# A change to a kernel

A Trainium2 kernel in raw Bass. Each change is traced through the code before it is run; then its result is given, and at the end why.

## The inputs

From the reference program:

~~~python
D_MODEL = 1024
BATCH = 1
SEQ = 512
DEPTH = 2
DA_HEADS = 4
DA_QK_DIM = 64
DA_V_DIM = 2 * DA_QK_DIM
DA_QK_WIDTH = DA_HEADS * 2 * DA_QK_DIM
DA_WIDTH = DA_HEADS * DA_V_DIM
ROPE_THETA = 500000.0
ROT_DIM = DA_QK_DIM // 4
Q_BLOCK = 128
HG_HEADS = 4
HG_K_DIM = 128
HG_V_DIM = 128
HG_K_WIDTH = HG_HEADS * HG_K_DIM
HG_V_WIDTH = HG_HEADS * HG_V_DIM
HG_CHUNK = 64
FFN_HIDDEN = -(-8 * D_MODEL // (3 * 256)) * 256
NORM_EPS = 1e-6
IN_SIZES = (DA_QK_WIDTH, DA_QK_WIDTH, DA_WIDTH,
            HG_K_WIDTH, HG_K_WIDTH, HG_K_WIDTH, HG_V_WIDTH, HG_V_WIDTH,
            D_MODEL, D_MODEL)
IN_WIDTH = sum(IN_SIZES)
D_MIX = D_MODEL
HEAD_DIM = 64
D_SC = D_MIX // 4
D_ATT = D_MIX // 2
D_CC = D_MIX // 4
N_Q_HEADS = D_ATT // HEAD_DIM
N_KV_HEADS = 2
GQA_GROUP = N_Q_HEADS // N_KV_HEADS
SC_WIDTH = 3
CC_WIDTH = 31
WINDOW = 128
BLOCK = 128
ROPE_THETA_2 = 10000.0
D_FF = 2816
LN_EPS = 1e-5
ALPHA = (2.0 * DEPTH) ** 0.25
BETA = (8.0 * DEPTH) ** -0.25
def setup_inputs(seed=0):
    out = dict(first_inputs(seed))
    for name, value in second_inputs(seed + 1).items():
        if name != "x":
            out[name + "_2"] = value
    return out
def setup_inputs(seed=0):
    import zlib
    import numpy as np
    out = dict(_drawn_inputs(seed))
    spreads = {}
    factors = {'da_norm': 4.342,
     'hg_norm': 6.102,
     'ffn_norm': 2.739,
     'attn_sink_2': 8.0,
     'cc_conv_b_2': 8.0,
     'cc_ln_g_2': 8.0,
     'cc_ln_b_2': 8.0}
    for name, (base, spread) in spreads.items():
        noise = np.random.default_rng([zlib.crc32(name.encode()), seed]).standard_normal(out[name].shape)
        drawn = base * np.exp(spread * noise) if base else spread * noise
        out[name] = __import__('jax').numpy.asarray(drawn.astype(out[name].dtype))
    for name, factor in factors.items():
        out[name] = (out[name] * factor).astype(out[name].dtype)
    return out
~~~

## The kernel

This version passes the check below. Parts that the changes do not touch are left out, as marked.

~~~python
import itertools
import math
from contextlib import ExitStack
import numpy as np
import concourse.bass as bass
from concourse import mybir
F32 = mybir.dt.float32
F32R = mybir.dt.float32r
U8 = mybir.dt.uint8
I32 = mybir.dt.int32
ALU = mybir.AluOpType
ACT = mybir.ActivationFunctionType
AXX = mybir.AxisListType.X
P = 128
D_MODEL = 1024
SEQ = 512
DEPTH = 2
KT = D_MODEL // P
FF = 2816
FT = FF // P
CHUNK = 8
DOWN_ROWS = FT - CHUNK
DOWN_ORDER = (4, 5, 6, 7, 0, 1, 2, 3)
IN_ORDER = tuple(range(KT))
# ... lines 25 to 28 left out
ALPHA = (2.0 * DEPTH) ** 0.25
# ... lines 30 to 35 left out
N_PROJ, N_AB, N_WO, N_GU, N_DOWN = 48, 8, 8, 2 * FT, FT
CH1 = N_PROJ + N_AB + N_WO + N_GU + N_DOWN
CENTRED = (0, 1, 2, 5, 3, 4, 6, 7)
# ... lines 39 to 59 left out
T2_SB, T2_SC, T2_SH, T2_Q, T2_K, T2_V, T2_CA, T2_CG = 0, 2, 4, 6, 10, 11, 12, 14
CC_TAPS = 31
IN_TILES = (12, 14, 13, 15, 6, 10, 11, 7, 8, 2, 4, 9, 3, 5, 0, 1)
N_FIRST = 7
# ... lines 64 to 72 left out
C_AN, C_FN, C_DN, C_HN, C_LBF, C_LBB, C_LAM, C_LI, C_OLI = 0, 8, 16, 20, 24, 28, 32, 36, 37
C_FIN = 38
NP1 = C_FIN + KT
C2_G = (0, 16, 32)
# ... lines 77 to 84 left out
def row(t, i):
    if isinstance(i, int):
        return t[:, i, :]
    return t[:, bass.ds(i, 1), :].rearrange("p a b -> p (a b)")
# ... lines 89 to 92 left out
def par(t, L, i):
    if isinstance(i, int):
        return t[:, L, i:i + 1]
    return t[:, L, bass.ds(i, 1)]
def cube(ap, b=P):
    return ap.rearrange("p (a b) -> p a b", b=b)
def build(nc, a_parked, a_x, a_wts, a_par1, a_par2, a_pos, a_c1, a_m1, a_c2, a_out):
    ctx = ExitStack()
    with ctx:
# ... lines 102 to 108 left out
        KB = 1024
        x_base = offset[0]
        x = place("x", [P, KT, SEQ])
        h_hi = place("h_hi", [P, KT, SEQ], F32R)
        h_lo = place("h_lo", [P, KT, SEQ], F32R)
        raw = place("raw", [P, 2, CHUNK * P])
        w_hi = place("w_hi", [P, 2, CHUNK, P], F32R)
        w_lo = place("w_lo", [P, 2, CHUNK, P], F32R)
        m_base = offset[0]
        M = place("M", [P, 48, SEQ])
        hid_hi = place("hid_hi", [P, FT, SEQ], F32R, at=m_base)
        hid_lo = place("hid_lo", [P, FT, SEQ], F32R, at=m_base + FT * 2 * KB)
# ... lines 121 to 129 left out
        par2 = place("par2", [P, 2, NP2])
        epsc = place("epsc", [P, 5])
        small = place("small", [P, 72])
# ... lines 133 to 152 left out
        rstd = tmp("rstd", 18)
        lnt = tmp("lnt", 19)
        stg = [tmp(f"stg{i}", 20 + i) for i in range(4)]
        mask_in = tmp("mask_in", 24, 2)
        squared = [tmp(f"squared{i}", 20 + i) for i in range(KT)]
        mu, mu_sq = tmp("mu", 28), tmp("mu_sq", 29)
# ... lines 159 to 181 left out
        PAD = CC_TAPS // 2
        up = tmp2("cc_padded", [P, 2, SEQ + 2 * PAD])
# ... lines 184 to 193 left out
        pT2 = [[tmp2(f"window_pT{j}{i}", [P, 3 * P]) for i in range(2)] for j in range(2)]
        cc = tmp2("cc_out", [P, 2, SEQ])
        high2 = (small[:, 0:2], small[:, 2:4])
# ... lines 197 to 202 stand in the diff
        ps += [ctx.enter_context(nc.psum_tensor(f"ps{i}", [P, SEQ], F32)) for i in range(5, 8)]
        rt = tmp("rt0", 26), tmp("rt1", 29)
        def view(t, off, *dims):
# ... lines 206 to 217 left out
        def sem(name):
            return ctx.enter_context(nc.semaphore(name))
# ... lines 220 to 226 left out
        s_wlo = sem("w_lo_ready")
        s_used = sem("chunk_used")
        s_bank = sem("bank_taken")
        s_pair = sem("pair_taken")
        s_ab = sem("ab_taken")
        s_xr = sem("x_ready")
        s_xp = sem("x_before_ln_ready")
# ... lines 234 to 247 left out
        s_musq = sem("mean_squared")
        s_mus = sem("mean_copied")
        s_xm = sem("mean_taken_by_pool")
        s_rstd = sem("rstd_ready")
        s_tg = sem("gate_scaled")
        s_silu = sem("silu_ready")
        s_hidf = sem("hidden_ready")
        s_hidh = sem("hidden_hi_ready")
        s_hidl = sem("hidden_lo_ready")
# ... lines 257 to 314 left out
        s_out = sem("output_written")
        s_xa = sem("x_scaled_by_final_norm")
# ... lines 317 to 322 stand in the diff
        q_vTp = sem("v2_transposed")
        q_vT = sem("v2_T_ready")
# ... lines 325 to 348 left out
        def layer1(L):
# ... lines 350 to 352 left out
            gu = wo + N_WO // 2
# ... lines 354 to 389 left out
        def _(eng):
# ... lines 391 to 397 left out
            def split_hi(pair, s):
                eng.wait_ge(s_raw[s], (pair + 1) * 16)
                eng.wait_ge(s_used, pair * 2 + s + 1)
                act(w_hi[:, s].rearrange("p a b -> p (a b)"), raw[:, s, :], ACT.Copy).then_inc(s_whi, 1)
# ... lines 402 to 405 left out
            def split_chunk(c):
                split_hi(c // 2, c % 2)
            def h_hi_of(version, i, k, gain):
                eng.wait_ge(s_xr, 8 * version + i + 1)
                act(h_hi[:, k, :], x[:, k, :], ACT.Copy, scale=gain(k)).then_inc(s_hhi, 1)
            def square(source, value, i, k):
                eng.wait_ge(source, value)
                act(squared[i][:], x[:, k, :], ACT.Square).then_inc(s_sq, 1)
# ... lines 414 to 420 left out
            def rstd_of(n, bank, width, eps_col):
                eng.wait_ge(s_squ, n + 1)
                act(lnt[:], bank[:], ACT.Ln, bias=epsc[:, eps_col:eps_col + 1], scale=1.0 / width)
                eng.drain()
                act(rstd[:], lnt[:], ACT.Exp, scale=-0.5).then_inc(s_rstd, 1)
            def statistics(n, pair):
# ... lines 427 to 450 stand in the diff
            eng.wait_ge(s_first, 48)
            eng.wait_ge(s_pre, 1)
            act(small[:, 16:32], small[:, 0:16], ACT.Exp).then_inc(s_sin, 1)
            split_hi(0, 0)
            split_hi(0, 1)
            eng.wait_ge(s_pre, 2)
            act(sin1[:], stg[2][:], ACT.Sin)
            act(cos1[:], stg[3][:], ACT.Sin).then_inc(s_sin, 1)
            eng.preload_act_table_set("natural_log_exp_and_others")
            eng.wait_ge(s_x, 16)
            for L in range(DEPTH):
# ... lines 462 to 469 left out
                act(small[:, 36:38], ps[6][:, 0:2], ACT.Exp).then_inc(s_lame, 1)
                def front_exp(h):
                    hh = L * HEADS + h
                    eng.wait_ge(g_zc, hh + 1)
                    act(KKs[h % 2][:], ZC[:], ACT.Exp, scale=-1.0).then_inc(g_e1, 1)
# ... lines 475 to 613 left out
                def merge(j, end):
                    for s in range(2):
# ... lines 616 to 621 left out
                        act(row(mg_hi, j * 2 + s), stg[s][:], ACT.Copy).then_inc(s_hhi, 1)
                eng.wait_ge(s_bank, L * N_PROJ + N_PROJ + 2)
# ... lines 624 to 632 left out
                g0, c0 = (C_FIN, 0) if L == DEPTH - 1 else (C_AN, L + 1)
                next_stage(2 * L + 2, p_down * 2 + DOWN_ROWS, DOWN_ORDER, lambda k: par(par1, c0, g0 + k),
                           L < DEPTH - 1)
            eng.dma_start(moves2[:], a_c2[:, 0:5 * P].rearrange("p (a b) -> p a b", b=P)).then_inc(s_const2, 16)
            eng.dma_start(band[:], a_c2[:, 5 * P:8 * P]).then_inc(s_const2, 16)
            eng.dma_start(cos2[:], a_c2[:, 8 * P:8 * P + SEQ]).then_inc(s_const2, 16)
# ... lines 639 to 658 stand in the diff
                        eng.wait_ge(s_xn, n * KT + j + 1)
                        act(x[:, k, :], x[:, k, :], ACT.Identity, scale=par(par2, L, C2_G[i] + k),
# ... lines 661 to 681 stand in the diff
                    eng.wait_ge(q_sk, L * QB + p // QB + 1)
                    if p >= 2:
# ... lines 684 to 689 left out
                def scale(p):
# ... lines 691 to 695 left out
                def copy_out(p):
# ... lines 697 to 701 left out
                    for i in range(2):
                        last = act(pT2[j][i][:, f0:f1], ps[(5, 2)[i]][:, f0:f1], ACT.Copy)
                    last.then_inc(q_pT, 1)
# ... lines 705 to 711 stand in the diff
                        eng.preload_act_table_set("natural_log_exp_and_others")
                for p in range(PAIRS + 1):
                    for n in chunks_done_before(p):
                        split_chunk(in0 + n + 2)
# ... lines 716 to 719 left out
                    if p == 0:
                        eng.wait_ge(q_vTp, L + 1)
                        act(vt2[:], ps[7][:], ACT.Copy).then_inc(q_vT, 1)
# ... lines 723 to 732 left out
                    if p == PAIRS - 1:
                        for i in range(2):
                            eng.wait_ge(q_ccx, L * 2 + i + 1)
                            act(usc[:, i, 1:1 + SEQ], cc[:, i, :], ACT.Square).then_inc(q_ccq, 1)
# ... lines 737 to 739 left out
                act(rstd[:], lnt[:], ACT.Exp, scale=-0.5).then_inc(q_ccr, 1)
                eng.preload_act_table_set("silu_and_others")
                for i in range(2):
                    eng.wait_ge(q_ccn, L * 2 + i + 1)
                    act(cc[:, i, :], cc[:, i, :], ACT.Silu, scale=par(par2, L, C2_CG + i),
                        bias=par(par2, L, C2_CLB + i))
                    eng.drain()
                    mixed_hi(6 + i, cc[:, i, :])
                eng.wait_ge(q_pv, P0 + PAIRS)
# ... lines 749 to 755 stand in the diff
        def _(eng):
            def add_squares(n, lo=1, hi=KT - 1):
                for i in range(lo, hi):
                    eng.wait_ge(s_sq, n * KT + i + 1)
                    eng.drain()
                    last = eng.tensor_tensor(squared[0][:], squared[0][:], squared[i][:], ALU.add)
# ... lines 762 to 764 left out
            for L in range(DEPTH):
                add_all_squares(2 * L)
                def cosines(h):
                    hh = L * HEADS + h
                    eng.wait_ge(s_bank, projected(L, h, T_K))
# ... lines 770 to 772 left out
                    eng.tensor_tensor(kr[:], row(M, T_K + h), cos1[:], ALU.mult).then_inc(s_rc, 1)
                cosines(0)
                for h in range(HEADS):
                    hh = L * HEADS + h
                    KK, BE = KKs[h % 2], BEs[h % 2]
                    eng.wait_ge(s_bank, projected(L, h, T_BG))
                    eng.tensor_scalar(row(M, T_BG + h), row(M, T_BG + h), GATE_FLOOR, None, ALU.max).then_inc(g_bc, 1)
# ... lines 780 to 800 left out
            eng.wait_ge(s_rstd, 5)
# ... lines 802 to 807 left out
            def layer_norm(i, L, order):
                n = 3 * L + i
                for j in range(1, 4):
                    eng.wait_ge(s_xp, n * 5 + j + 1)
                    eng.drain()
                    last = eng.tensor_tensor(sq[0][:], x[:, order[0], :] if j == 1 else sq[0][:], x[:, order[j], :],
                                             ALU.add)
                last.then_inc(s_xs, 1)
                add_squares(5 + n, 1, 6)
                eng.wait_ge(s_xc, n * KT + 6)
                eng.tensor_tensor(sq[1][:], x[:, order[4], :], x[:, order[5], :], ALU.add)
                eng.wait_ge(s_xc, n * KT + 7)
                eng.drain()
# ... lines 821 to 826 stand in the diff
                layer_norm(0, L, DOWN_ORDER)
                for t in range(QB):
# ... lines 829 to 838 left out
        def _(eng):
            tt, ts, stt = eng.tensor_tensor, eng.tensor_scalar, eng.scalar_tensor_tensor
            for s in (s_wlo, s_used, s_bank, s_pair, s_ab):
                eng.sem_inc(s, 2)
            def split_lo(pair, s):
                eng.wait_ge(s_whi, pair * 2 + s + 1)
                tt(w_lo[:, s].rearrange("p a b -> p (a b)"), raw[:, s, :],
                   w_hi[:, s].rearrange("p a b -> p (a b)").bitcast(F32), ALU.subtract).then_inc(s_wlo, 1)
            def split_chunk(c):
                split_lo(c // 2, c % 2)
            def h_lo_of(hv, i, k, gain):
                eng.wait_ge(s_hhi, 8 * hv + i + 1)
                stt(h_lo[:, k, :], x[:, k, :], gain(k), h_hi[:, k, :].bitcast(F32),
                    ALU.mult, ALU.subtract).then_inc(s_hlo, 1)
            def next_stage(c0, order, bank, hv, gain):
                for i, k in enumerate(order):
                    eng.wait_ge(s_used, c0 + i + 3)
                    tt(x[:, k, :], x[:, k, :], bank(k)[:], ALU.add).then_inc(s_xr, 1)
                    split_chunk(c0 + i + 2)
                    h_lo_of(hv, i, k, gain)
            def down_rows(pair0):
# ... lines 860 to 890 stand in the diff
            eng.wait_ge(s_first, 48)
            tt(small[:, 16:24], par1[:, 0, C_LBF:C_LBF + 8], par1[:, 1, C_LBF:C_LBF + 8], ALU.max)
            eng.drain()
            tt(small[:, 0:8], par1[:, 0, C_LBF:C_LBF + 8], small[:, 16:24], ALU.subtract)
            tt(small[:, 8:16], par1[:, 1, C_LBF:C_LBF + 8], small[:, 16:24], ALU.subtract)
            eng.drain()
            eng.sem_inc(s_pre, 1)
# ... lines 898 to 939 left out
            for L in range(DEPTH):
# ... lines 941 to 1002 left out
                def first(j, s, split=True):
# ... lines 1004 to 1060 left out
                for h in range(HEADS):
# ... lines 1062 to 1190 left out
                    tt(row(oa_lo, h), stg[0][:], row(oa_hi, h).bitcast(F32), ALU.subtract).then_inc(s_olo, 1)
# ... lines 1192 to 1198 left out
                with eng.Fori(0, N_AB // 2) as j:
                    for s in range(2):
                        n = j * 2 + s
                        eng.wait_ge(s_used, (p_ab + j) * 2 + s + 3)
                        eng.wait_ge(s_msig, L * KT + n + 1)
                        tt(stg[s][:], ps[2 * s][:], row(M, j + T_GATES[s]), ALU.mult)
                        tt(stg[2 + s][:], ps[2 * s + 1][:], row(M, j + T_GATES[2 + s]), ALU.mult).then_inc(s_ab, 1)
                        split_lo(p_ab + j + 1, s)
                        eng.drain()
                        tt(stg[s][:], stg[s][:], stg[2 + s][:], ALU.add).then_inc(s_m, 1)
                        eng.wait_ge(s_hhi, (3 * L + 1) * KT + n + 1)
                        tt(row(mg_lo, n), stg[s][:], row(mg_hi, n).bitcast(F32), ALU.subtract).then_inc(s_hlo, 1)
                next_stage(p_wo * 2, IN_ORDER, lambda k: ps[k % 2], 3 * L + 2, lambda k: par(par1, L, C_FN + k))
                gate_up(p_gu, L, 2 * L + 2)
# ... lines 1213 to 1226 stand in the diff
                    if j >= 5:
                        eng.drain()
                    eng.wait_ge(s_used, c0 + j + 3)
                    evacuate(k).then_inc(s_xp if j < 5 else s_xc, 1)
                    if j == 4:
# ... lines 1232 to 1234 left out
                        centre(0).then_inc(s_xc, 1)
                        centre(1).then_inc(s_xc, 1)
                    elif j == 5:
# ... lines 1238 to 1273 stand in the diff
                    for _ in range(n):
                        i, t = divmod(next(taps), CC_TAPS)
                        if i == 2:
# ... lines 1277 to 1282 left out
                        else:
                            eng.drain()
                            last = stt(y, shifted, w, y, ALU.mult, ALU.add)
                            if t == CC_TAPS - 1:
                                last.then_inc(q_ccb, 1)
# ... lines 1288 to 1294 stand in the diff
                    tt(usc[:, i, 1:1 + SEQ], row(M, T2_SC + i), row(M, T2_SH + i), ALU.mult)
                    eng.drain()
                    ts(ysc[:, i, :], usc[:, i, 0:SEQ], par(par2, L, i * SC_TAPS + C2_SW), None, ALU.mult)
# ... lines 1298 to 1301 left out
                def short_output(i):
                    eng.drain()
                    eng.wait_ge(s_bank, bank0 + IN_TILES.index(T2_SB + i) + 3)
                    tt(ysc[:, i, :], ysc[:, i, :], row(M, T2_SB + i), ALU.mult).then_inc(q_y, 1)
                def mixed_lo(k, src):
                    eng.wait_ge(q_mhi, L * KT + MIX_ORDER.index(k) + 1)
                    tt(mixed[:, MIXED[k][1], :], src, mixed[:, MIXED[k][0], :].bitcast(F32),
                       ALU.subtract).then_inc(q_mlo, 1)
                def rotate_k(g):
# ... lines 1311 to 1314 left out
                    tt(kk2[:, g, :], kk2[:, g, :], ktmp[:, g, :], ALU.add).then_inc(q_q, 1)
                def rotate_q(t):
# ... lines 1317 to 1320 left out
                    tt(q2[t % 2][:], q2[t % 2][:], qtmp[:], ALU.add).then_inc(q_q, 1)
                def masked_max(p):
# ... lines 1323 to 1325 left out
                    for i in range(2):
                        eng.tensor_tensor_reduce(held(scored[j][i], p % QB), sc[:, i, f0:f1], band[:, f0:f1], DA_SCALE,
                                                 -3.0e38, ALU.add, ALU.max, high2[j][:, i:i + 1])
                    eng.drain()
                    stt(bias2[j], high2[j], -1.0, sinks2[:, 2 * t:2 * t + 2], ALU.mult, ALU.min).then_inc(q_nm, 1)
# ... lines 1331 to 1337 stand in the diff
                    eng.memset(usc[:, :, a:a + 1], 0.0)
                ts(sinks2, par2[:, L, C2_SINK:C2_SINK + 8], -1.0, None, ALU.mult)
                split_chunk(in0 + 3)
# ... lines 1341 to 1356 left out
                for p in range(PAIRS + 1):
# ... lines 1358 to 1374 left out
                    if p == 15:
# ... lines 1376 to 1379 left out
                        for i in range(2):
                            stt(cc[:, i, :], ps[6][:], -1.0 / 256, cc[:, i, :], ALU.mult, ALU.add).then_inc(q_ccx, 1)
# ... lines 1382 to 1388 left out
                for i in range(2):
                    tt(cc[:, i, :], cc[:, i, :], rstd[:], ALU.mult).then_inc(q_ccn, 1)
                mixed_lo(1, ysc[:, 1, :])
                for i in range(2):
                    mixed_lo(6 + i, cc[:, i, :])
# ... lines 1394 to 1401 stand in the diff
            def three(out, s, b, hi, lo, start, stop):
                mm(out, w_hi[:, s, b, :], hi, start=start, stop=False, skip_group_check=True)
                mm(out, w_hi[:, s, b, :], lo, start=False, stop=False, skip_group_check=True)
                return mm(out, w_lo[:, s, b, :], hi, start=False, stop=stop, skip_group_check=True)
            def chunk(out, s, k0=0, n=CHUNK, b0=0, hi=h_hi, lo=h_lo):
                for k in range(n):
                    last = three(out, s, b0 + k, hi[:, k0 + k, :], lo[:, k0 + k, :], k == 0, k == n - 1)
                return last
            def first_pair(pair0, banks, split0, order, bank_free, sums, sums_after=0):
                for s in range(2):
                    eng.wait_ge(s_wlo, pair0 * 2 + s + 3)
                    bank_free(s)
                    for i, k in enumerate(order):
                        if s == 0:
                            eng.wait_ge(s_hlo, split0 + i + 1)
                        last = three(banks[s][:], s, k, h_hi[:, k, :], h_lo[:, k, :], i == 0, i == KT - 1)
# ... lines 1418 to 1448 stand in the diff
                    for s in range(2):
                        eng.wait_ge(s_wlo, pair * 2 + s + 3)
# ... lines 1451 to 1457 stand in the diff
            def down(pair0, f, centre=None):
                eng.wait_ge(s_pair, FT * (f + 1) + 1)
                def turn(j, first):
                    for s in range(2):
                        eng.wait_ge(s_wlo, (pair0 + j) * 2 + s + 3)
                        hi, lo = row(hid_hi, j * 2 + s), row(hid_lo, j * 2 + s)
                        for n in DOWN_ORDER:
                            if first and s == 0 and n == 2:
                                eng.wait_ge(s_pair, FT * (f + 1) + 2)
                            last = three(ps[n][:], s, n, hi, lo, first and s == 0, False)
                        last.then_inc(s_used, 1)
                eng.wait_ge(s_hidl, FT * (f + 1) - 2)
# ... lines 1470 to 1473 left out
                for i, n in enumerate(DOWN_ORDER):
                    s = i % 2
                    eng.wait_ge(s_wlo, pair0 * 2 + DOWN_ROWS + i + 3)
# ... lines 1477 to 1487 left out
            for L in range(DEPTH):
# ... lines 1489 to 1661 left out
                with eng.Fori(1, N_AB // 2) as j:
                    for s in range(2):
                        eng.wait_ge(s_wlo, (p_ab + j) * 2 + s + 3)
                        eng.wait_ge(s_ab, L * N_AB + j * 2 + s + 1)
                        chunk(ps[2 * s][:], s, n=4, b0=0, hi=oa_hi, lo=oa_lo)
                        chunk(ps[2 * s + 1][:], s, n=4, b0=4, hi=ob_hi, lo=ob_lo).then_inc(s_used, 1)
                merged0 = 8 * (3 * L + 1)
                for n in range(N_WO):
                    s = n % 2
                    eng.wait_ge(s_wlo, p_wo * 2 + n + 3)
# ... lines 1672 to 1679 left out
                    last.then_inc(s_used, 1)
                def wo_bank(s):
                    eng.wait_ge(s_xr, 8 * (2 * L + 1) + KT - 1 + s)
                gate_up(p_gu, L, lambda: first_pair(p_gu, ps[0:2], 8 * (3 * L + 2), IN_ORDER, wo_bank,
                                                    lambda: stats(2 * L + 1)))
                down(p_down, L)
# ... lines 1686 to 1710 stand in the diff
                    chunk(ps[n % 2][:], n % 2).then_inc(s_used, 1)
                def partner_of_q(t):
                    eng.wait_ge(s_bank, bank0 + IN_TILES.index(T2_Q + t) + 3)
                    if t >= 2:
                        eng.wait_ge(q_mlo, L * KT + t - 1)
                    mm(ps[6 + t % 2][:], moves2[:, 0, :], row(M, T2_Q + t), start=True, stop=True).then_inc(q_qsw, 1)
                def copies_of_k():
                    eng.wait_ge(s_bank, bank0 + IN_TILES.index(T2_K) + 3)
# ... lines 1719 to 1725 stand in the diff
                n = N_FIRST - 1
                eng.wait_ge(s_wlo, in0 + n + 3)
                eng.wait_ge(s_bank, bank0 + n + 1)
# ... lines 1729 to 1732 left out
                last.then_inc(s_used, 1)
                filled = itertools.count()
                def fill(steps):
                    for _ in range(steps):
# ... lines 1737 to 1739 left out
                        if k == 0:
                            eng.wait_ge(s_wlo, in0 + n + 3)
                            eng.wait_ge(s_bank, bank0 + n + 1)
                        last = three(ps[s][:], s, k, h_hi[:, k, :], h_lo[:, k, :], k == 0, k == KT - 1)
                        if k == KT - 1:
                            last.then_inc(s_used, 1)
# ... lines 1746 to 1830 left out
                for n in range(2, N_OUT2):
                    s = n % 2
                    eng.wait_ge(s_wlo, p_out * 2 + n + 3)
                    j = n - 2
                    if j < 5:
                        eng.wait_ge(s_xp, (3 * L + 1) * 5 + j + 1)
                    else:
                        eng.wait_ge(s_xc, (3 * L + 1) * KT + CENTRED.index(j) + 1)
                    out_steps(s, 0, 6)
# ... lines 1840 to 1849 stand in the diff
    ones = np.ones((P, P), np.float32)
    half = 8
# ... lines 1852 to 1888 left out
def feed_forward(w_gu, w_down):
    gu = by_output(w_gu).reshape(2, FT, P, CHUNK, P).transpose(1, 0, 2, 3, 4)
    rows = w_down.reshape(FT, P, KT, P)
    last = rows[DOWN_ROWS:].transpose(2, 1, 0, 3)[list(DOWN_ORDER)]
    return [gu.reshape(N_GU, P, CHUNK, P), rows[:DOWN_ROWS], last]
def tiles(v):
    return v.reshape(-1, P).T
def kernel(**inputs):
# ... lines 1897 to 1929 left out
    par2 = np.zeros((P, 2, NP2), np.float32)
# ... lines 1931 to 1954 left out
~~~

## The check

Each version is built for the chip and then run in the instruction-level simulator with its race detector on. The run must end, and the outputs must be finite and agree with the reference within bounds. A version can fail by a data race, a semaphore race, a deadlock, NaN or inf, wrong values, a read of memory that it has not written, or a refusal by the build. The simulator fills memory that was never written with NaN and refuses most reads of bytes that still belong to an earlier tile.

## Change 1, to the kernel above

~~~diff
--- before.py
+++ after.py
@@ -197,6 +197,7 @@
         bias2 = (small[:, 4:6], small[:, 6:8])
         sums2 = (small[:, 8:10], small[:, 10:12])
         sinks2 = small[:, 16:24]
+        folded_sums = small[:, 24:26]
         ps = [ctx.enter_context(nc.psum_tensor(f"ps{i}", [P, SEQ], F32)) for i in range(3)]
         sc = ctx.enter_context(nc.psum_tensor("sc", [P, 2, SEQ], F32))
         ps += [sc[:, 0, :], sc[:, 1, :]]
@@ -317,6 +318,11 @@
         s_mu = sem("feature_sums_ready")
         s_xc = sem("x_centered")
         s_xn = sem("x_normalized")
+        s_fhi = sem("centred_hi_ready")
+        s_flo = sem("centred_lo_ready")
+        s_fold = sem("centred_tile_used")
+        s_fst = sem("gain_and_bias_sums_ready")
+        s_fg = sem("centred_gate_scaled")
         q_sk = sem("sink_columns_written")
         q_y = sem("sc_output_ready")
         q_ksw = sem("k_copies_ready")
@@ -427,24 +433,26 @@
                 split_hi(pair + 1, 0)
                 rstd_of(n, ps[7], D_MODEL, 0)
                 split_hi(pair + 1, 1)
-            def gate_up(pair0, f, scaled):
-                def turn(j, split_done=False):
+            def gate_up(pair0, f, scaled, folded=None):
+                def turn(j, splits=(0, 1), folded=None):
                     for t in range(2):
                         pair = pair0 + j * 2 + t
                         n = f * FT + j * 2 + t
-                        if t == 1 or not split_done:
-                            split_hi(pair + 1, 0)
-                            split_hi(pair + 1, 1)
+                        for s in splits if t == 0 else (0, 1):
+                            split_hi(pair + 1, s)
                         if scaled:
                             eng.wait_ge(s_tg, n + 1)
                             act(stg[t][:], stg[t][:], ACT.Silu).then_inc(s_silu, 1)
+                        elif folded is not None and t == 0:
+                            eng.wait_ge(s_fg, folded + 1)
+                            act(stg[0][:], stg[0][:], ACT.Silu, bias=folded_sums[:, 1:2]).then_inc(s_silu, 1)
                         else:
                             eng.wait_ge(s_used, pair * 2 + 3)
                             act(stg[t][:], ps[2 * t][:], ACT.Silu).then_inc(s_silu, 1)
                         eng.wait_ge(s_hidf, n + 1)
                         act(row(hid_hi, j * 2 + t), stg[t][:], ACT.Copy).then_inc(s_hidh, 1)
                 eng.preload_act_table_set("silu_and_others")
-                turn(0, split_done=scaled)
+                turn(0, splits=() if scaled else (0, 1) if folded is None else (1,), folded=folded)
                 with eng.Fori(1, FT // 2) as j:
                     turn(j)
                 eng.preload_act_table_set("natural_log_exp_and_others")
@@ -639,20 +647,25 @@
             eng.dma_start(sin2[:], a_c2[:, 8 * P + SEQ:8 * P + 2 * SEQ]).then_inc(s_const2, 16)
             def layer_norm(i, L, c0, order):
                 n = 3 * L + i
-                squares = 0
-                for j in range(KT):
+                to_matmul = n < 3 * DEPTH - 1
+                def centred(q):
+                    k = order[CENTRED[q]]
+                    square(s_xc, n * KT + q + 1, q, k)
+                    if to_matmul:
+                        act(h_hi[:, k, :], x[:, k, :], ACT.Copy, scale=par(par2, L, C2_G[i] + k)).then_inc(s_fhi, 1)
+                for j in range(KT - 1):
                     split_chunk(c0 + j + 2)
-                    while squares < {4: 3, 5: 6, 6: 7, 7: 8}.get(j, 0):
-                        square(s_xc, n * KT + squares + 1, squares, order[CENTRED[squares]])
-                        squares += 1
+                    for q in {4: range(3), 5: range(3, 6), 6: (6,)}.get(j, ()):
+                        centred(q)
+                centred(7)
+                split_chunk(c0 + 9)
                 eng.wait_ge(s_mu, n + 1)
                 act(mu_sq[:], ps[5][:], ACT.Square, scale=1.0 / D_MODEL).then_inc(s_musq, 1)
                 act(mu[:], ps[5][:], ACT.Copy, scale=1.0 / D_MODEL).then_inc(s_mus, 1)
                 eng.wait_ge(s_var, n + 1)
                 act(lnt[:], lnt[:], ACT.Ln, bias=epsc[:, 4:5])
                 eng.drain()
-                act(rstd[:], lnt[:], ACT.Exp, scale=-0.5).then_inc(s_rstd, 1)
-                to_matmul = n < 3 * DEPTH - 1
+                act(ps[4][:], lnt[:], ACT.Exp, scale=-0.5).then_inc(s_rstd, 1)
                 for j in range(KT + 1):
                     if j < KT:
                         k = order[j]
@@ -661,21 +674,30 @@
                             bias=par(par2, L, C2_B[i] + k)).then_inc(s_xr, 1)
                     if j and to_matmul:
                         k = order[j - 1]
+                        q = CENTRED.index(j - 1)
+                        if q < KT - 1:
+                            eng.wait_ge(s_fold, n * (KT - 1) + q + 1)
+                        else:
+                            eng.wait_ge(s_used, c0 + KT + 3)
                         eng.wait_ge(s_xr, 8 * (V2 + n) + j)
                         act(h_hi[:, k, :], x[:, k, :], ACT.Copy).then_inc(s_hhi, 1)
+                    if j == 2 and to_matmul:
+                        split_chunk(c0 + KT + 2)
             eng.wait_ge(s_const, 96)
             for L in range(DEPTH):
                 p_gu1, p_down1, p_in, p_out, p_gu2, p_down2 = layer2(L)
                 if L == 0:
                     statistics(4, p_gu1)
-                gate_up(p_gu1, 2 + 2 * L, L == 0)
+                gate_up(p_gu1, 2 + 2 * L, L == 0, 3 * L - 1 if L else None)
                 split_pairs(p_down1, DOWN_ROWS // 2)
                 layer_norm(0, L, p_down1 * 2 + DOWN_ROWS, DOWN_ORDER)
                 in0, bank0, P0 = p_in * 2, BANK2 + L * N_IN2, L * PAIRS
                 def take(n):
                     func = ACT.Sigmoid if n in SIGMOID_CHUNKS else ACT.Copy
                     eng.wait_ge(s_used, in0 + n + 3)
-                    act(row(M, IN_TILES[n]), ps[n % 2][:], func).then_inc(s_bank, 1)
+                    if n == 1:
+                        eng.wait_ge(s_bank, bank0 + 3)
+                    act(row(M, IN_TILES[n]), ps[2 if n == 2 else n % 2][:], func).then_inc(s_bank, 1)
                 def exps(p):
                     j, qb = p % 2, p % QB
                     eng.wait_ge(q_nm, P0 + p + 1)
@@ -705,7 +727,7 @@
                 def mixed_hi(k, src):
                     act(mixed[:, MIXED[k][0], :], src, ACT.Copy).then_inc(q_mhi, 1)
                 eng.preload_act_table_set("sigmoid_and_others")
-                for n in range(N_FIRST):
+                for n in range(1, N_FIRST):
                     split_chunk(in0 + n + 2)
                     take(n)
                     if n == SIGMOID_CHUNKS[-1]:
@@ -749,7 +771,7 @@
                 mixed_hi(5, ps[7][:])
                 eng.preload_act_table_set("natural_log_exp_and_others")
                 layer_norm(1, L, p_out * 2, IN_ORDER)
-                gate_up(p_gu2, 3 + 2 * L, False)
+                gate_up(p_gu2, 3 + 2 * L, False, 3 * L + 1)
                 split_pairs(p_down2, DOWN_ROWS // 2)
                 layer_norm(2, L, p_down2 * 2 + DOWN_ROWS, DOWN_ORDER)
         @block.gpsimd
@@ -821,6 +843,8 @@
                 eng.tensor_tensor(sq[1][:], sq[1][:], x[:, order[6], :], ALU.add).then_inc(s_q, 1)
                 add_squares(5 + n, 6, 7).then_inc(s_sqp, 1)
                 eng.wait_ge(s_mus, n + 1)
+                if n < 3 * DEPTH - 1:
+                    eng.wait_ge(s_flo, n * KT + KT)
                 for j in range(2, KT):
                     eng.tensor_tensor(x[:, order[j], :], x[:, order[j], :], mu[:], ALU.subtract).then_inc(s_xm, 1)
             for L in range(DEPTH):
@@ -860,31 +884,36 @@
                 with eng.Fori(0, DOWN_ROWS // 2) as j:
                     for s in range(2):
                         split_lo(pair0 + j + 1, s)
-            def gate_up(pair0, f, n_rstd=None):
+            def gate_up(pair0, f, n_rstd=None, folded=False):
                 scaled = n_rstd is not None
-                with eng.Fori(0, FT // 2) as j:
-                    for t in range(2):
-                        pair = pair0 + j * 2 + t
-                        n = f * FT + j * 2 + t
-                        split_lo(pair + 1, 0)
-                        split_lo(pair + 1, 1)
-                        eng.wait_ge(s_used, pair * 2 + 4)
-                        up = ps[2 * t + 1][:]
-                        if scaled:
-                            eng.wait_ge(s_rstd, n_rstd)
-                            tt(stg[t][:], ps[2 * t][:], rstd[:], ALU.mult).then_inc(s_tg, 1)
-                            tt(stg[2 + t][:], ps[2 * t + 1][:], rstd[:], ALU.mult).then_inc(s_pair, 1)
-                            up = stg[2 + t][:]
-                            eng.drain()
-                        eng.wait_ge(s_silu, n + 1)
-                        done = tt(stg[t][:], stg[t][:], up, ALU.mult)
-                        done.then_inc(s_hidf, 1)
-                        if not scaled:
-                            eng.drain()
-                            eng.sem_inc(s_pair, 1)
-                        eng.wait_ge(s_hidh, n + 1)
-                        tt(row(hid_lo, j * 2 + t), stg[t][:], row(hid_hi, j * 2 + t).bitcast(F32),
-                           ALU.subtract).then_inc(s_hidl, 1)
+                def turn(j, t, splits=(0, 1)):
+                    pair = pair0 + j * 2 + t
+                    n = f * FT + j * 2 + t
+                    for s in splits:
+                        split_lo(pair + 1, s)
+                    eng.wait_ge(s_used, pair * 2 + 4)
+                    up = ps[2 * t + 1][:]
+                    if scaled:
+                        eng.wait_ge(s_rstd, n_rstd)
+                        tt(stg[t][:], ps[2 * t][:], rstd[:], ALU.mult).then_inc(s_tg, 1)
+                        tt(stg[2 + t][:], ps[2 * t + 1][:], rstd[:], ALU.mult).then_inc(s_pair, 1)
+                        up = stg[2 + t][:]
+                        eng.drain()
+                    eng.wait_ge(s_silu, n + 1)
+                    done = tt(stg[t][:], stg[t][:], up, ALU.mult)
+                    done.then_inc(s_hidf, 1)
+                    if not scaled:
+                        eng.drain()
+                        eng.sem_inc(s_pair, 1)
+                    eng.wait_ge(s_hidh, n + 1)
+                    tt(row(hid_lo, j * 2 + t), stg[t][:], row(hid_hi, j * 2 + t).bitcast(F32),
+                       ALU.subtract).then_inc(s_hidl, 1)
+                if folded:
+                    turn(0, 0, splits=(1,))
+                    turn(0, 1)
+                with eng.Fori(1 if folded else 0, FT // 2) as j:
+                    turn(j, 0)
+                    turn(j, 1)
             def x_lo(hv, i, k):
                 eng.wait_ge(s_hhi, 8 * hv + i + 1)
                 tt(h_lo[:, k, :], x[:, k, :], h_hi[:, k, :].bitcast(F32), ALU.subtract).then_inc(s_hlo, 1)
@@ -1213,14 +1242,29 @@
                 down_rows(p_down)
                 g0, c0 = (C_FIN, 0) if L == DEPTH - 1 else (C_AN, L + 1)
                 next_stage(p_down * 2 + DOWN_ROWS, DOWN_ORDER, lambda k: ps[k], 3 * L + 3, lambda k: par(par1, c0, g0 + k))
-            def layer_norm(i, L, c0, order, evacuate, hv):
+            def layer_norm(i, L, c0, order, evacuate, hv, folded_to=None, folded_done=None):
                 n = 3 * L + i
+                to_matmul = folded_to is not None
                 def centre(j):
                     k = order[j]
                     return stt(x[:, k, :], ps[4][:], -1.0 / (4 * P), x[:, k, :], ALU.mult, ALU.add)
+                def centred_lo(q):
+                    if to_matmul:
+                        k = order[CENTRED[q]]
+                        eng.wait_ge(s_fhi, n * KT + q + 1)
+                        stt(h_lo[:, k, :], x[:, k, :], par(par2, L, C2_G[i] + k), h_hi[:, k, :].bitcast(F32), ALU.mult,
+                            ALU.subtract).then_inc(s_flo, 1)
                 def take_mean(j):
                     k = order[j]
-                    tt(x[:, k, :], x[:, k, :], mu[:], ALU.subtract)
+                    stt(x[:, k, :], ps[5][:], -1.0 / D_MODEL, x[:, k, :], ALU.mult, ALU.add)
+                def take_folded():
+                    eng.wait_ge(s_fst, n + 1)
+                    eng.tensor_copy(folded_sums, ps[6][:, 0:2])
+                    eng.wait_ge(s_used, c0 + KT + 3)
+                    eng.drain()
+                    stt(folded_to, mu[:], folded_sums[:, 0:1], ps[0][:], ALU.mult, ALU.subtract)
+                    eng.drain()
+                    stt(folded_to, folded_to, -1.0, ps[4][:], ALU.mult, ALU.mult).then_inc(folded_done, 1)
                 for j, k in enumerate(order):
                     if j == 0 and n == 0:
                         eng.wait_ge(s_xa, KT)
@@ -1238,36 +1282,52 @@
                         centre(6)
                         centre(3).then_inc(s_xc, 1)
                         centre(4).then_inc(s_xc, 1)
-                    split_chunk(c0 + j + 2)
+                    if j < KT - 1:
+                        split_chunk(c0 + j + 2)
                     if j == 4:
                         centre(2).then_inc(s_xc, 1)
+                        centred_lo(0)
+                        centred_lo(1)
                     elif j == 5:
                         centre(7)
+                        centred_lo(2)
+                        centred_lo(3)
+                        centred_lo(4)
+                    elif j == 6:
+                        centred_lo(5)
+                        centred_lo(6)
+                eng.drain()
+                centred_lo(7)
+                eng.wait_ge(s_mu, n + 1)
+                take_mean(0)
+                take_mean(1)
                 eng.wait_ge(s_musq, n + 1)
                 eng.wait_ge(s_squ, 6 + n)
                 stt(lnt[:], ps[7][:], 1.0 / D_MODEL, mu_sq[:], ALU.mult, ALU.subtract).then_inc(s_var, 1)
-                eng.wait_ge(s_mus, n + 1)
-                take_mean(0)
-                take_mean(1)
+                split_chunk(c0 + 9)
                 eng.drain()
                 eng.wait_ge(s_rstd, 6 + n)
-                to_matmul = n < 3 * DEPTH - 1
                 for j in range(KT + 2):
                     if j < KT:
                         k = order[j]
                         if j >= 2:
                             eng.wait_ge(s_xm, n * 6 + j - 1)
-                        tt(x[:, k, :], x[:, k, :], rstd[:], ALU.mult).then_inc(s_xn, 1)
+                        tt(x[:, k, :], x[:, k, :], ps[4][:], ALU.mult).then_inc(s_xn, 1)
                     if j >= 2 and to_matmul:
                         x_lo(hv, j - 2, order[j - 2])
-            def feed_forward(i, L, gu, dn, hv, f, n_rstd=None):
-                gate_up(gu, f, n_rstd)
+                    if j == 3 and to_matmul:
+                        split_chunk(c0 + KT + 2)
+                    if j == 6 and to_matmul:
+                        take_folded()
+            def feed_forward(i, L, gu, dn, hv, f, n_rstd, folded_to, folded_done):
+                gate_up(gu, f, n_rstd, n_rstd is None)
                 down_rows(dn)
                 layer_norm(i, L, dn * 2 + DOWN_ROWS, DOWN_ORDER,
-                           lambda k: stt(x[:, k, :], ps[k][:], 0.5 / ALPHA, x[:, k, :], ALU.mult, ALU.add), hv)
+                           lambda k: stt(x[:, k, :], ps[k][:], 0.5 / ALPHA, x[:, k, :], ALU.mult, ALU.add), hv,
+                           folded_to, folded_done)
             for L in range(DEPTH):
                 p_gu1, p_down1, p_in, p_out, p_gu2, p_down2 = layer2(L)
-                feed_forward(0, L, p_gu1, p_down1, 7 + 3 * L, 2 + 2 * L, None if L else 5)
+                feed_forward(0, L, p_gu1, p_down1, 7 + 3 * L, 2 + 2 * L, None if L else 5, row(M, T2_CA), s_bank)
                 in0, bank0, P0 = p_in * 2, BANK2 + L * N_IN2, L * PAIRS
                 taps = itertools.count()
                 def convolve(n):
@@ -1288,7 +1348,10 @@
                 def gated(i):
                     eng.wait_ge(s_bank, bank0 + 2 * i + 4)
                     eng.drain()
-                    tt(up[:, i, PAD:PAD + SEQ], row(M, T2_CA + i), row(M, T2_CG + i), ALU.mult)
+                    if i == 0:
+                        stt(up[:, 0, PAD:PAD + SEQ], row(M, T2_CA), folded_sums[:, 1:2], row(M, T2_CG), ALU.add, ALU.mult)
+                    else:
+                        tt(up[:, i, PAD:PAD + SEQ], row(M, T2_CA + i), row(M, T2_CG + i), ALU.mult)
                     eng.drain()
                 def short_input(i):
                     eng.wait_ge(s_bank, bank0 + IN_TILES.index(T2_SH + i) + 3)
@@ -1331,7 +1394,6 @@
                 def inverses(p):
                     eng.wait_ge(q_p, 2 * (P0 + p + 1))
                     eng.reciprocal(sums2[p % 2], sums2[p % 2]).then_inc(q_rc, 1)
-                split_chunk(in0 + 2)
                 for a, b in ((0, PAD), (PAD + SEQ, SEQ + 2 * PAD)):
                     eng.memset(up[:, :, a:b], 0.0)
                 for a in (0, SEQ + 1):
@@ -1394,8 +1456,12 @@
                 mixed_lo(5, ps[7][:])
                 assert next(taps) >= 2 * CC_TAPS
                 layer_norm(1, L, p_out * 2, IN_ORDER,
-                           lambda k: stt(x[:, k, :], ps[k % 2][:], 1.0 / ALPHA, x[:, k, :], ALU.mult, ALU.add), 8 + 3 * L)
-                feed_forward(2, L, p_gu2, p_down2, 9 + 3 * L, 3 + 2 * L)
+                           lambda k: stt(x[:, k, :], ps[k % 2][:], 1.0 / ALPHA, x[:, k, :], ALU.mult, ALU.add), 8 + 3 * L,
+                           stg[0][:], s_fg)
+                if L < DEPTH - 1:
+                    feed_forward(2, L, p_gu2, p_down2, 9 + 3 * L, 3 + 2 * L, None, stg[0][:], s_fg)
+                else:
+                    feed_forward(2, L, p_gu2, p_down2, 9 + 3 * L, 3 + 2 * L, None, None, None)
         @block.tensor
         def _(eng):
             mm = eng.matmul
@@ -1418,31 +1484,26 @@
                     last.then_inc(s_used, 1)
                     if s == sums_after:
                         sums()
-            def paced_pair(pair0, banks, split0, order):
-                for i in range(KT + 2):
-                    for s, j in ((0, i), (1, i - 2)):
+            def paced(c, banks, split0, order, lag):
+                for i in range(KT + lag):
+                    for d, j in ((0, i), (1, i - lag)):
                         if not 0 <= j < KT:
                             continue
+                        s = (c + d) % 2
                         if j == 0:
-                            eng.wait_ge(s_wlo, pair0 * 2 + s + 3)
-                        if s == 0:
+                            eng.wait_ge(s_wlo, c + d + 3)
+                        if d == 0:
                             eng.wait_ge(s_hlo, split0 + j + 1)
                         k = order[j]
-                        last = three(banks[s][:], s, k, h_hi[:, k, :], h_lo[:, k, :], j == 0, j == KT - 1)
+                        last = three(banks[d][:], s, k, h_hi[:, k, :], h_lo[:, k, :], j == 0, j == KT - 1)
                         if j == KT - 1:
                             last.then_inc(s_used, 1)
-            def plain(pair0, n_pairs, taken0, j0=0):
-                with eng.Fori(j0, n_pairs) as j:
-                    for s in range(2):
-                        eng.wait_ge(s_wlo, (pair0 + j) * 2 + s + 3)
-                        eng.wait_ge(s_bank, taken0 + j * 2 + s + 1)
-                        chunk(ps[s][:], s).then_inc(s_used, 1)
             def stats(n):
                 eng.wait_ge(s_sqp, n + 1)
                 mm(ps[7][:], ones[:], squared[0][:], start=True, stop=False)
                 eng.wait_ge(s_sq, n * KT + KT)
                 mm(ps[7][:], ones[:], squared[KT - 1][:], start=False, stop=True).then_inc(s_squ, 1)
-            def gate_up(pair0, f, first):
+            def gate_up(pair0, f, first, folded=False):
                 def turn(j, t):
                     pair = pair0 + j * 2 + t
                     eng.wait_ge(s_pair, f * FT + j * 2 + t + 1)
@@ -1451,7 +1512,11 @@
                         chunk(ps[2 * t + s][:], s).then_inc(s_used, 1)
                 eng.wait_ge(s_pair, f * FT + 1)
                 first()
-                turn(0, 1)
+                if folded:
+                    eng.wait_ge(s_wlo, pair0 * 2 + 6)
+                    chunk(ps[3][:], 1).then_inc(s_used, 1)
+                else:
+                    turn(0, 1)
                 with eng.Fori(1, FT // 2) as j:
                     turn(j, 0)
                     turn(j, 1)
@@ -1686,25 +1751,56 @@
             def centre_sum(n):
                 eng.wait_ge(s_xs, n + 1)
                 mm(ps[4][:], ones[:], sq[0][:], start=True, stop=True).then_inc(s_cs, 1)
-            def layer_norm(i, L, last_tile):
-                n = 3 * L + i
+            def sums(n, last_tile):
                 eng.wait_ge(s_q, n + 1)
                 mm(ps[5][:], ones[:], sq[1][:], start=True, stop=False)
                 eng.wait_ge(s_xc, n * KT + KT)
                 mm(ps[5][:], ones[:], x[:, last_tile, :], start=False, stop=True).then_inc(s_mu, 1)
                 stats(5 + n)
+            def folded_chunk(i, L, c, order, bank_free):
+                n = 3 * L + i
+                def step(q):
+                    k = order[CENTRED[q]]
+                    eng.wait_ge(s_flo, n * KT + q + 1)
+                    last = three(ps[0][:], 0, k, h_hi[:, k, :], h_lo[:, k, :], q == 0, q == KT - 1)
+                    last.then_inc(s_fold if q < KT - 1 else s_used, 1)
+                eng.wait_ge(s_wlo, c + 3)
+                bank_free()
+                step(0)
+                step(1)
+                sums(n, order[-1])
+                for q in range(2, KT - 1):
+                    step(q)
+                for k in range(KT):
+                    gain_and_bias = par2[:, L, C2_G[i] + k:C2_G[i] + k + 9:8]
+                    mm(ps[6][:, 0:2], w_hi[:, 0, k, :].bitcast(F32), gain_and_bias, start=(k == 0), stop=False)
+                    last = mm(ps[6][:, 0:2], w_lo[:, 0, k, :].bitcast(F32), gain_and_bias, start=False, stop=(k == KT - 1))
+                last.then_inc(s_fst, 1)
+                step(KT - 1)
+            def after_down(i, L, c):
+                folded_chunk(i, L, c, DOWN_ORDER, lambda: eng.wait_ge(s_xp, (3 * L + i) * 5 + 5))
             def down_bank(s):
                 eng.wait_ge(s_xr, 8 * 2 * DEPTH + 5 + s)
             for L in range(DEPTH):
                 p_gu1, p_down1, p_in, p_out, p_gu2, p_down2 = layer2(L)
                 h1 = 8 * (6 + 3 * L)
-                gate_up(p_gu1, 2 + 2 * L, (lambda: paced_pair(p_gu1, ps[0:2], h1, DOWN_ORDER)) if L else
-                        (lambda: first_pair(p_gu1, ps[0:2], h1, DOWN_ORDER, down_bank, lambda: stats(4))))
+                def folded_gate_up(i, l, pair0, h, f, order):
+                    if order is DOWN_ORDER:
+                        after_down(i, l, pair0 * 2)
+                    else:
+                        folded_chunk(i, l, pair0 * 2, order, lambda: eng.wait_ge(s_xc, (3 * l + i) * KT + 7))
+                    eng.wait_ge(s_pair, f * FT + 2)
+                    paced(pair0 * 2 + 1, ps[1:3], h, order, 3)
+                if L:
+                    gate_up(p_gu1, 2 + 2 * L, lambda: folded_gate_up(2, L - 1, p_gu1, h1, 2 + 2 * L, DOWN_ORDER), True)
+                else:
+                    gate_up(p_gu1, 2 + 2 * L,
+                            lambda: first_pair(p_gu1, ps[0:2], h1, DOWN_ORDER, down_bank, lambda: stats(4)))
                 down(p_down1, 2 + 2 * L, lambda: centre_sum(3 * L))
-                layer_norm(0, L, DOWN_ORDER[-1])
                 in0, bank0, P0 = p_in * 2, BANK2 + L * N_IN2, L * PAIRS
                 eng.wait_ge(s_bank, bank0 + 2)
-                paced_pair(p_in, ps[0:2], h1 + 8, DOWN_ORDER)
+                after_down(0, L, in0)
+                paced(in0 + 1, ps[1:3], h1 + 8, DOWN_ORDER, 3)
                 def in_chunk(n):
                     eng.wait_ge(s_wlo, in0 + n + 3)
                     eng.wait_ge(s_bank, bank0 + n + 1)
@@ -1719,7 +1815,7 @@
                     for g in range(2):
                         mm(ps[(2, 3)[g]][:], moves2[:, 1 + g, :], M[:, T2_K, :], start=True, stop=True)
                         mm(ps[(5, 4)[g]][:], moves2[:, 3 + g, :], M[:, T2_K, :], start=True, stop=True).then_inc(q_ksw, 1)
-                for n in range(2, N_FIRST - 1):
+                for n in range(3, N_FIRST - 1):
                     in_chunk(n)
                 eng.wait_ge(s_const2, 64)
                 partner_of_q(0)
@@ -1840,10 +1936,10 @@
                     if n == 4:
                         centre_sum(3 * L + 1)
                     out_steps(s, 6, 8)
-                layer_norm(1, L, KT - 1)
-                gate_up(p_gu2, 3 + 2 * L, lambda: paced_pair(p_gu2, ps[0:2], h1 + 16, IN_ORDER))
+                gate_up(p_gu2, 3 + 2 * L, lambda: folded_gate_up(1, L, p_gu2, h1 + 16, 3 + 2 * L, IN_ORDER), True)
                 down(p_down2, 3 + 2 * L, lambda: centre_sum(3 * L + 2))
-                layer_norm(2, L, DOWN_ORDER[-1])
+                if L == DEPTH - 1:
+                    sums(3 * L + 2, DOWN_ORDER[-1])
 def constants():
     p = np.arange(P)
     ident = np.eye(P, dtype=np.float32)
~~~

### Trace

1. The diff, in order.
- `folded_sums = small[:, 24:26]`; semaphores `s_fhi`, `s_flo`, `s_fold`, `s_fst`, `s_fg`.
- ACT `gate_up`: new `folded` argument and a wait on `s_fg`.
- ACT `layer_norm`: early `h_hi` from centred x, rstd into `ps[4]`, `s_fold` waits, moved splits. `take` reads `ps[2]` for n = 2 and drops n = 0.
- Pool: waits `s_flo` before subtracting `mu`.
- DVE: `gate_up` unrolls turn 0; `layer_norm` writes early `h_lo`, takes means from `ps[5]`, adds `take_folded`; `gated(0)` adds the bias.
- PE: `folded_chunk` uses `ps[0]`, `ps[6][:, 0:2]` and the sums in `ps[5]`, `ps[7]`; `paced` uses `ps[1:3]`.

2. Operand legality. `gain_and_bias` is `par2[:, L, C2_G[i] + k:C2_G[i] + k + 9:8]`, two float32 columns eight apart. The weights are bitcast to F32, so both operands have one dtype, and the output is PSUM. In `take_folded`, the first `stt` has `mu` in SBUF and `ps[0]` in PSUM; the second has `folded_to` in SBUF and `ps[4]` in PSUM. The Trainium skill's PSUM page allows a VectorE instruction one PSUM tensor input, and each has one. The rstd write by ACT into `ps[4]` is float32. Pool still takes `mu` from SBUF, so it touches no PSUM. No refusal follows from these lines.

3. Banks at n = 0, order (4,5,6,7,0,1,2,3). PE waits `s_xp >= 5` before `ps[0]`; the fifth `s_xp` is the evacuation at j = 4, k = 0, which is bank 0. Bank 4 left at j = 0, bank 5 at j = 1, bank 6 at j = 2, bank 7 at j = 3. ACT writes `ps[4]` only after `s_var`, issued by DVE after its `centre` reads, the last followed by `eng.drain()`. The bank handover closes.

4. Can `h_hi` be overwritten while the folded chunk reads it? Position j-1 has q = `CENTRED.index(j - 1)`: 0, 1, 2, 4, 5, 3, 6, 7. For q < 7 ACT waits `s_fold >= n*7 + q + 1`; for q = 7 it waits `s_used >= c0 + 11`, the increment of `step(7)`. `h_lo` follows through `s_hhi`. Five folded norms contribute seven `s_fold` each, so the n*7 base agrees. Closed.

5. Chunk slots. With c0 the first of eight down chunks, c0+8 is the folded one. ACT splits c0+8 at j = 6, c0+9 after `centred(7)`, and c0+10 after j = 2 of the second loop. The last needs `s_used >= c0 + 11`, again `step(7)`. That step needs `s_flo` 8, issued by DVE before it waits on `s_mu`. DVE splits c0+8, c0+9 and c0+10 in the same sequence. No cycle appears at n = 0: `sums` follows steps 0 and 1, waits `s_xc` 8, and releases `s_mu`.

6. Does x change too early? DVE's `take_mean(0)` and `take_mean(1)` follow `centred_lo(7)`, whose `s_fhi` wait covers ACT's squares and copies. They also follow `s_mu`, which needs Pool's `s_q`. Pool itself waits `s_flo >= n*KT + KT` before changing the other six tiles. Closed for the folded norms.

7. Bank 5 after `s_mu`. DVE runs `stt(x[:, k, :], ps[5][:], ...)` while ACT runs `act(mu_sq[:], ps[5][:], ...)` and `act(mu[:], ps[5][:], ...)`. Both streams wait only for `s_mu`, so nothing orders the reads. The Trainium skill's PSUM page says ScalarE and VectorE reads of one bank and quadrant collide on hardware, and reads against reads are included. Here both sides only read the same bytes, so there is no value-ordering hazard. The printed lines do not settle whether the simulator reports a read against a read. This remains open as a B risk, met at n = 0.

8. `s_bank` with two incrementers. For n = 0 DVE's `take_folded` increments it; ACT's `take(1)` waits `s_bank >= bank0 + 3` first, so ACT's increments come after DVE's. `in_chunk(3)` waits `bank0 + 4`, meaning `ps[1]` taken; chunk 4 waits `bank0 + 5`, by which time `ps[0]` and `ps[2]` are read. `partner_of_q(0)` waits `bank0 + 4 + 3` before writing `ps[6]`, after DVE's copy of `ps[6][:, 0:2]`. Closed.

9. `paced(in0 + 1, ps[1:3], ...)`: c is odd, so d = 0 uses slot 1 and bank 1, d = 1 uses slot 0 and bank 2. ACT's `take` reads `ps[2]` for n = 2 and `ps[1]` for n = 1. These agree.

10. Does the count of `s_fg` match its waits? Its only increment is `.then_inc(folded_done, 1)` in `take_folded`, called once per folded norm at j = 6. The `folded_done` values are:
- n = 0 (after the first feed-forward, L = 0): `row(M, T2_CA), s_bank`, so `s_fg` stays 0.
- n = 1 (`layer_norm(1, 0, ...)`): `stg[0][:], s_fg`, so `s_fg` becomes 1.
- n = 2: `s_fg` becomes 2.
- n = 3: `s_bank`.
- n = 4: `s_fg` becomes 3.
- n = 5: `None`.

The initial list `for s in (s_wlo, s_used, s_bank, s_pair, s_ab): eng.sem_inc(s, 2)` does not hold `s_fg`. The semaphore is created by this diff, so unchanged lines outside it cannot increment it.

11. The waits. ACT calls `gate_up(p_gu2, 3 + 2 * L, False, 3 * L + 1)`. At L = 0, `folded` is 1; `scaled` is False, and turn 0 with t = 0 takes the branch `eng.wait_ge(s_fg, folded + 1)`, so it waits for 2. Step 10 gives 1 at that point. The later waits are 3 against 2 (L = 1, `p_gu1`) and 5 against 3 (L = 1, `p_gu2`). The index is the norm number n, but the norms with i = 0 do not increment `s_fg`.

12. Can the missing increment still arrive? The second comes from DVE in `layer_norm(2, 0, ...)`. Before it, DVE runs `gate_up(gu, f, n_rstd, n_rstd is None)` with `folded` True. Its `turn(0, 0, splits=(1,))` reaches `eng.wait_ge(s_silu, n + 1)`. That `s_silu` is incremented only by the Silu that ACT issues after its `s_fg` wait. ACT waits for DVE and DVE waits for ACT. PE, once its issued work is done, stops on `s_pair` or `s_wlo`. The cycle holds on every schedule.

13. Remaining places, briefly. `row(M, T2_CA)` is written after `s_used >= c0 + 11`, past all down reads of the aliased hidden tile. `folded_sums` of n = 0 is read by `gated(0)` after `s_bank >= bank0 + 4` and not rewritten until n = 1. With `n_rstd` given, DVE keeps its loop from 0, as the first feed-forward needs.

14. Weighing. The certain fault is the `s_fg` count: ACT waits for 2 in the first layer's second feed-forward, where only 1 can be reached, and DVE cannot move to supply the other. The unordered reads of bank 5 come earlier but are only a possible report, since both are reads. The forecast is a deadlock, with a bank-conflict report as the lesser possibility.

Verdict before the run: it deadlocks (chance of passing: 3 in 100).

### Result

The version failed with a data race.

~~~text
PsumBankConflict: PSUM bank conflict (core 0): Activation READ(ps5) and the earlier DVE READ(ps5) both use PSUM bank 5, partitions 0-31, and nothing orders them: the earlier instruction is DVE instruction #1448 and engine Activation is only synchronized with DVE instructions through #1445.
Prior Instruction I-6851 : DVE TensorScalarPtr out=[dt.float32@x_49_set+2560:[[4096, 128], [1, 512]]] in=[dt.float32@ps5_set:[[512, 128], [1, 512]], -0.0009765625, dt.float32@x_49_set+2560:[[4096, 128], [1, 512]]] op0=AluOpType.mult reverse0=False op1=AluOpType.add reverse1=False apply_transpose=False is_tensor_scalar_addr=False is_scalar_tensor_tensor=True is_tensor_tensor_scan=False negate_second_output=False 
Current Instruction I-2176 : ACT Activation wait:S[feature_sums_ready]>=1 out=[dt.float32@mu_sq_97_set:[[512, 128], [1, 512]]] in=[dt.float32@ps5_set:[[512, 128], [1, 512]], 0, 0.0009765625, 0] func=ActivationFunctionType.Square  update:S[mean_squared]++1
~~~

## Trying a fix

Step 7: Activation instruction I-2176, the `mu_sq` Square, and DVE #1448, `take_mean`, both read `ps5`, ordered only behind `s_mu`. DVE must wait for `s_mus`, which follows both ACT reads. Steps 10 to 12 hold too: `s_fg` waits need counts 1, 2, 3, not norm numbers plus one.

~~~diff
--- before.py
+++ after.py
@@ -689,5 +689,5 @@
                 if L == 0:
                     statistics(4, p_gu1)
-                gate_up(p_gu1, 2 + 2 * L, L == 0, 3 * L - 1 if L else None)
+                gate_up(p_gu1, 2 + 2 * L, L == 0, 2 * L - 1 if L else None)
                 split_pairs(p_down1, DOWN_ROWS // 2)
                 layer_norm(0, L, p_down1 * 2 + DOWN_ROWS, DOWN_ORDER)
@@ -772,5 +772,5 @@
                 eng.preload_act_table_set("natural_log_exp_and_others")
                 layer_norm(1, L, p_out * 2, IN_ORDER)
-                gate_up(p_gu2, 3 + 2 * L, False, 3 * L + 1)
+                gate_up(p_gu2, 3 + 2 * L, False, 2 * L)
                 split_pairs(p_down2, DOWN_ROWS // 2)
                 layer_norm(2, L, p_down2 * 2 + DOWN_ROWS, DOWN_ORDER)
@@ -1300,4 +1300,5 @@
                 centred_lo(7)
                 eng.wait_ge(s_mu, n + 1)
+                eng.wait_ge(s_mus, n + 1)
                 take_mean(0)
                 take_mean(1)
~~~

ACT issues the Square and the Copy, whose increment is `s_mus`, without waiting for DVE's `take_mean`, so the new wait orders the `ps[5]` reads and closes no cycle. The `s_fg` waits become 1, 2 and 3, matching norms 1, 2 and 4. What remains is a fault that the early stop hid, such as another use of `small[:, 24:26]` in lines left out. A pass is more likely than not. Chance of passing: 77 in 100.

The patched version passed the check.

The run confirms that the patched version builds, ends and agrees with the reference; it was not run on a chip. The new wait cures the conflict. It gives up the overlap of DVE's first two subtractions with ACT's reads of `ps[5]`, and makes the `s_mu` wait above it redundant. No run tested the `s_fg` hunks alone, so the deadlock they remove rests on the count in the printed lines.

## Why change 1 failed

The deciding rule is the one on the Trainium skill's PSUM page, which the check enforces: two engines on one bank and quadrant need an order, reads against reads included. Before the change, DVE subtracted `mu[:]` in SBUF after waiting for `s_mus`, so only ACT read the bank at that point. On a chip, overlapping reads would raise `PSUM_COLLISION`, status 1004, with mostly wrong data for the colliding readers.

The trace in hindsight. Step 7 found the exact pair, then went wrong: "Here both sides only read the same bytes, so there is no value-ordering hazard", leaving it a "B risk". The page it had just cited includes reads against reads, and a chip returns mostly wrong data to colliding readers, so the same bytes on both sides are no protection.

Step 14 then ranked a certain deadlock first, although the missing order of step 7 is equally certain and is met at n = 0. The first blocked `s_fg` wait comes only after n = 1.

The count in steps 10 to 12 agrees with the printed code, but the failing run stopped before it, so no run showed that deadlock.

To carry over. When a change gives an engine a new access to a PSUM bank, as when its read moves from an SBUF copy to the bank behind it, check that semaphores order it, directly or through a chain, against every other engine's access to that bank and quadrant, reads included.
